# A change to a kernel

A Trainium2 kernel in raw Bass. Each change is traced through the code before it is run; then its result is given, and at the end why.

## The inputs

From the reference program:

~~~python
D_MODEL = 1024
BATCH = 1
SEQ = 256
DEPTH = 2
N_MIXERS = 2
Q_BLOCK = 128
ROPE_THETA = 10000.0
NORM_EPS = 1e-6
DIFF_HEAD_DIM = 64
DIFF_HEADS = D_MODEL // (2 * DIFF_HEAD_DIM)
DIFF_QK_WIDTH = DIFF_HEADS * 2 * DIFF_HEAD_DIM
DIFF_V_DIM = 2 * DIFF_HEAD_DIM
DIFF_V_WIDTH = DIFF_HEADS * DIFF_V_DIM
MLA_NOPE = 128
MLA_ROPE = 64
MLA_QK_DIM = MLA_NOPE + MLA_ROPE
MLA_V = 128
MLA_HEADS = D_MODEL // MLA_V
MLA_Q_LORA = 3 * D_MODEL // 8
MLA_KV_LORA = D_MODEL // 4
MLA_A_WIDTH = MLA_Q_LORA + MLA_KV_LORA + MLA_ROPE
N_GROUPS = 8
EXPERTS_PER_GROUP = 8
N_EXPERTS = N_GROUPS * EXPERTS_PER_GROUP
TOP_K = 2
EXPERT_FF = D_MODEL // 4
DEPTH_2 = 1
HEAD_DIM = 64
N_HEADS_SWA = D_MODEL // (2 * HEAD_DIM)
N_KV_SWA = max(1, N_HEADS_SWA // 4)
N_HEADS_FOX = D_MODEL // (2 * HEAD_DIM)
WINDOW = 128
BLOCK = 128
D_FF = ((8 * D_MODEL // 3 + 127) // 128) * 128
CONV_WIDTH = 3
EPS = 1e-6
NEG = -1e30
Q_A = N_HEADS_SWA * HEAD_DIM
KV_A = N_KV_SWA * HEAD_DIM
F_B = N_HEADS_FOX
def setup_inputs(seed=0):
    out = dict(first_inputs(seed))
    for name, value in second_inputs(seed + 1).items():
        if name != "x":
            out[name + "_2"] = value
    return out
def setup_inputs(seed=0):
    import zlib
    import numpy as np
    out = dict(_drawn_inputs(seed))
    spreads = {}
    factors = {'diff_lambda_k2': 4.106,
     'mla_q_a_norm': 5.603,
     'mla_kv_a_norm': 2.992,
     'mla_q_norm': 7.694,
     'mla_k_norm': 5.313,
     'moe_b_group': 3.882,
     'moe_b_expert': 3.93,
     'b_ada_2': 3.371,
     'g_attn_2': 7.717,
     'b_f_2': 3.42,
     'sinks_2': 170.309,
     'g_mlp_2': 4.803,
     'conv_b_2': 8.0}
    for name, (base, spread) in spreads.items():
        noise = np.random.default_rng([zlib.crc32(name.encode()), seed]).standard_normal(out[name].shape)
        drawn = base * np.exp(spread * noise) if base else spread * noise
        out[name] = __import__('jax').numpy.asarray(drawn.astype(out[name].dtype))
    for name, factor in factors.items():
        out[name] = (out[name] * factor).astype(out[name].dtype)
    return out
~~~

## The kernel

This version passes the check below. Parts that the changes do not touch are left out, as marked.

~~~python
import math
from contextlib import ExitStack
import numpy as np
import concourse.bass as bass
from concourse import mybir
ALU = mybir.AluOpType
ACT = mybir.ActivationFunctionType
F32 = mybir.dt.float32
I32 = mybir.dt.int32
AX = mybir.AxisListType.X
P = 128
S = 256
TT = S // P
D = 1024
DC = D // P
# ... lines 16 to 18 left out
NB = 512
# ... lines 20 to 32 left out
HEADS = 8
ROT = 64
MLA_Q, MLA_KV, MLA_QK, NOPE = 384, 256, 192, 128
# ... lines 36 to 39 left out
SPAN = 3 * P
# ... lines 41 to 71 left out
    before = (np.arange(P)[:, None] < np.arange(P)[None, :]).astype(np.float32)
# ... lines 73 to 77 left out
def build(nc, t, out):
    with ExitStack() as ctx:
# ... lines 80 to 86 left out
        def sem(name):
            return Signal(ctx.enter_context(nc.semaphore(name)))
        counted_up = {}
        def shared(kind, total):
            if kind not in counted_up:
                counted_up[kind] = [ctx.enter_context(nc.semaphore(kind)), 0]
            signal = Signal(*counted_up[kind])
            counted_up[kind][1] += total
            return signal
        X = sb("X", [P, TT, D])
        hn = sb("hn", [P, TT, D])
        hT = sb("hT", [P, DC, S])
        ring = sb("ring", [P, RING, UNIT])
        A = sb("A", [P, 8192])
        BC = sb("BC", [P, 10240])
        konst = sb("konst", [P, sum(KEPT.values())])
        pT = sb("pT", [P, 2 * SPAN])
        stat = sb("stat", [P, 512])
# ... lines 105 to 109 left out
        ident, ones, before = at["ident"], at["ones"], at["before"]
# ... lines 111 to 115 left out
        gains = sb("gains", [P, 2, 2, DC])
# ... lines 117 to 139 left out
        bank = [ctx.enter_context(nc.psum_tensor(f"bank{i}", [P, NB], F32)) for i in range(8)]
# ... lines 141 to 143 left out
        unit_done = sem("unit_done")
        dve_step, pool_step = sem("dve_step"), sem("pool_step")
# ... lines 146 to 169 left out
        def slot(u):
            s = units[u][2]
            return ring[:, s, :] if s < RING else BC[:, (s - RING) * UNIT:(s - RING + 1) * UNIT]
        def load_unit(sp, u):
            view, src, s, nth, earlier = units[u]
            if earlier is not None:
                sp.wait_ge(*unit_done(earlier + 1))
            sp.dma_start(view(slot(u)), src).then_inc(unit_full[s].sem, 16)
        def unit_here(pe, u):
            pe.wait_ge(*unit_full[units[u][2]](16 * units[u][3]))
        class Stage:
            tensor = vector = scalar = gpsimd = sync = staticmethod(lambda eng: None)
        def norm_stage(tile_ready, gain, shift=None, extra=(), late_root=False):
# ... lines 183 to 197 left out
            def scale(dve, tt):
# ... lines 199 to 212 left out
            def evac(eng, tt, scalar):
# ... lines 214 to 216 left out
                for k in range(4):
                    c = k + 4 * scalar
                    dst, ps = hT[:, c, tt * P:(tt + 1) * P], bank[4 + 2 * tt + scalar][:, k * P:(k + 1) * P]
# ... lines 220 to 235 left out
        def turned_tile(norm):
            def ready(pe, tt):
                if tt == 1:
                    norm.turn(pe, 1)
                norm.tile(pe, tt)
            return ready
        def close_tensor(pe, products, norm):
# ... lines 243 to 250 stand in the diff
            norm.evac(dve, 0, 0)
            products.add(dve, 1, 1)
            norm.scale(dve, 1)
            norm.evac(dve, 1, 0)
        def close_scalar(act, norm):
# ... lines 256 to 263 stand in the diff
            products.add(dve, 1, 1)
            norm.evac(dve, 1, 0)
        def close_tensor_short(pe, products, norm):
# ... lines 267 to 270 left out
        class OutStage:
# ... lines 272 to 284 left out
            def evac_heads(self, eng, tt, g):
                eng.wait_ge(*self.turned(2 * tt + g + 1))
                dst = hT[:, 4 * g:4 * g + 4, tt * P:(tt + 1) * P]
                ps = self.turn_bank(tt, g)[:, :].rearrange("p (c s) -> p c s", c=4)
# ... lines 289 to 297 left out
            def heads_in(self, pe, tt, c):
                pe.wait_ge(*(self.out_v if c >= 4 else self.out_a)(tt + 1))
            def pieces(self, pe, first, last):
# ... lines 301 to 306 stand in the diff
                                         stop=(c == DC - 1))
                    if c == DC - 1:
                        i.then_inc(self.summed.sem, 1)
            def product(self, pe, n):
                for u, view, cn, _ in self.blocks[n][1]:
# ... lines 312 to 317 left out
                    i.then_inc(unit_done.sem, 1)
            def add(self, dve, tt, n):
                if tt == 0:
                    dve.wait_ge(*self.summed(n + 1))
                else:
                    dve.wait_ge(*unit_done(self.blocks[n][1][-1][0] + 1))
                self.add_to(tt, n, bank[2 * (1 - tt) + n][:, :]).then_inc(self.added.sem, 1)
            def ready(self, eng, tt):
                eng.wait_ge(*self.added(2 * (tt + 1)))
            def tensor(self, pe, i, heads_ready):
                if self.heads_norm:
                    if i == HEADS - 1:
# ... lines 330 to 336 stand in the diff
                        self.turn_heads(pe, 0, 1, heads_ready)
                    counts = (0, 2, 2, 2, 2, 2, 2, 2)
                if i >= HEADS:
                    self.pieces(pe, sum(counts[:i - HEADS]), sum(counts[:i - HEADS + 1]))
                if i == 2 * HEADS - 1:
                    self.turn_heads(pe, 1, 0, heads_ready)
                    self.left = sum(counts)
# ... lines 344 to 346 left out
            def scalar(self, act, i):
                if i == (HEADS - 1 if self.heads_norm else HEADS):
                    self.evac_heads(act, 0, 0)
                if i == 2 * HEADS - 1:
                    self.evac_heads(act, 1, 0)
            def vector(self, dve, i):
                if self.heads_norm:
                    if i in (HEADS - 2, 2 * HEADS - 2):
                        self.heads_norm(dve, i // HEADS, 0)
                    if i == HEADS + 1:
# ... lines 357 to 362 stand in the diff
                self.evac_heads(dve, 1, 1)
        def project_stage(name, ready, lhs, blocks, evac, fold=None, sbanks=(0, 1, 2, 3)):
            st = Stage()
            copied = shared("product_copied", TT * len(blocks))
            def ps(n, tt):
# ... lines 368 to 370 left out
            def tensor(pe):
                for n, (w, parts) in enumerate(blocks):
                    if n >= 2:
                        pe.wait_ge(*copied(2 * (n - 1)))
                    total = sum(p[2] for p in parts)
                    for tiles in ([(0,), (1,)] if n == 0 else [(0, 1)]):
                        if n == 0:
                            ready(pe, tiles[0])
                        seen = 0
                        for u, view, cn, keep in parts:
                            unit_here(pe, u)
                            for tt in tiles:
                                for c in range(cn):
                                    i = nc.tensor.matmul(ps(n, tt)[:, 0:w], lhs(seen + c, tt), view(slot(u))[:, c, :],
                                                         start=(seen + c == 0), stop=(seen + c == total - 1))
                            seen += cn
                            if tiles[-1] == 1:
                                i.then_inc((unit_done if not keep else kept[0]).sem, 1)
# ... lines 389 to 395 left out
            def block_ready(eng, n):
                if n in kept_of:
                    eng.wait_ge(*kept[0](kept_of[n]))
                else:
                    eng.wait_ge(*unit_done(last_unit(n) + 1))
            def drain(eng):
                for n, (w, parts) in enumerate(blocks):
                    block_ready(eng, n)
                    for tt in range(TT):
                        evac(eng, n, tt, ps(n, tt)[:, 0:w]).then_inc(copied.sem, 1)
                    if fold:
                        fold(eng, n)
            st.tensor, st.drain, st.copied = tensor, drain, copied
# ... lines 409 to 423 left out
        def turn_stage(name, ready, jobs, scalar_only=False, fill_ready=None, bank0=4):
# ... lines 425 to 431 left out
            def tensor(pe):
                ready(pe)
                for f, fill in enumerate(fills):
                    if f >= 2:
                        left(pe, f - 2)
                    if fill_ready:
                        fill_ready(pe, f)
                    for k, (src, w, dst, scale) in enumerate(fill):
                        for tt in range(TT):
                            i = nc.tensor.transpose(bank[bank0 + f % 2][0:w, k * S + tt * P:k * S + (tt + 1) * P],
                                                    src(tt), ident)
                    i.then_inc(turned.sem, 1)
            def evac(eng, scalar):
                for f, fill in enumerate(fills):
# ... lines 446 to 448 left out
                    for k, (src, w, dst, scale) in enumerate(fill):
                        ps = bank[bank0 + f % 2][0:w, k * S:(k + 1) * S]
# ... lines 451 to 459 left out
            def vector(dve):
                evac(dve, False)
            def scalar(act):
                evac(act, True)
            def done(eng):
                eng.wait_ge(*out_v(by_scalar.count(False)))
                eng.wait_ge(*out_a(by_scalar.count(True)))
            st.tensor, st.vector, st.scalar, st.ready = tensor, vector, scalar, done
# ... lines 468 to 474 stand in the diff
            outs = 1 if mix else maps
            scored, masked, maxed = (shared("head_scored", maps * items), shared("head_masked", maps * items),
                                     shared("head_maxed", TT * sink))
            exped, mixed, turned = (shared("head_exped", items), shared("head_mixed", items if mix else 0),
                                    shared("head_turned", items))
            copied, summed, stored = (shared("head_copied", items), shared("head_summed", items),
# ... lines 481 to 489 left out
            def tensor(pe):
                ready(pe)
                def score(i):
# ... lines 493 to 498 stand in the diff
                            x = nc.tensor.matmul(scores(i, m)[:, 0:w], q(tt), k(0, w), start=(j == 0),
                                                 stop=(j == len(pairs) - 1))
                        x.then_inc(scored.sem, 1)
                def turn(i):
                    tt, h, w = place(i)
                    pe.wait_ge(*(mixed if mix else exped)(i + 1))
                    if i >= 1:
                        pe.wait_ge(*copied(i))
# ... lines 507 to 511 left out
                def sum_v(i):
                    tt, h, w = place(i)
                    pe.wait_ge(*copied(i + 1))
# ... lines 515 to 521 left out
                                                 start=(j == 0), stop=(j == tt))
                    x.then_inc(summed.sem, 1)
                for i in range(ahead):
# ... lines 525 to 538 stand in the diff
            def heads_out(eng, tt, g):
                if heads_ready:
                    heads_ready(eng, tt, g)
                else:
                    eng.wait_ge(*stored(HEADS * tt + 4 * g + 4))
            def vector(dve):
# ... lines 545 to 589 left out
                for i in range(items):
                    if i >= 1:
                        store(i - 1)
                    if i + 2 < items:
# ... lines 594 to 599 stand in the diff
            def scalar(act):
                def exps(i):
                    tt, h, w = place(i)
                    if h < sink:
                        act.wait_ge(*maxed(sink * tt + h + 1))
                    for m in range(maps):
                        if h >= sink:
                            act.wait_ge(*masked(maps * i + m + 1))
                        x = nc.scalar.activation(SC[:, i % 3, m, 0:w], SC[:, i % 3, m, 0:w], ACT.Exp, scale=-1.0,
                                                 bias=nmax[:, i % 3, m:m + 1], accum_out=den[:, i % 3, m:m + 1])
                    if h < sink:
                        x = nc.scalar.activation(dsink[:, i % 3, :], dsink[:, i % 3, :], ACT.Exp)
                    x.then_inc(exped.sem, 1)
                def copy(i):
                    tt, h, w = place(i)
                    act.wait_ge(*turned(i + 1))
                    if i >= 3:
                        act.wait_ge(*summed(i - 2))
                    nc.scalar.activation(turned_p[:, i % 3, 0:outs * w], turn_bank[:, 0:outs * w],
                                         ACT.Copy).then_inc(copied.sem, 1)
                exps(0)
                exps(1)
                for i in range(items):
                    copy(i)
                    if i + 2 < items:
# ... lines 625 to 630 stand in the diff
                    out.scalar(act, i)
                if squares:
                    act.wait_ge(*stored(items))
                    squares(act, items - 1)
# ... lines 635 to 639 left out
        def start_sync(sp):
            def ld(dst, src, signal=loaded):
                sp.dma_start(dst, src).then_inc(signal.sem, 16)
# ... lines 643 to 655 stand in the diff
            for k, name in enumerate(("q1", "k1", "q2", "k2")):
                ld(BC[:, k * ROT:(k + 1) * ROT], t["diff_lambda_" + name][0].partition_broadcast(P))
            ld(ccol, t["c_2"].rearrange("a (p c) -> p (a c)", c=DC))
            ld(subln, t["diff_subln"].rearrange("a p -> p a"))
# ... lines 660 to 666 left out
            for layer in range(2):
                ld(router_b[:, layer, 0:GROUPS], t["moe_b_group"][layer].partition_broadcast(P))
                ld(router_b[:, layer, GROUPS:], t["moe_b_expert"][layer].partition_broadcast(P))
            ld(gains2[:, 0, :], t["g_attn_2"].rearrange("(p c) -> p c", c=DC))
# ... lines 671 to 680 stand in the diff
        lam_exp = sem("lam_exp")
# ... lines 682 to 688 stand in the diff
            have_small(dve)
            l = BC[:, 0:4 * ROT].rearrange("p (k d) -> p k d", k=4)
            pr = BC[:, 4 * ROT:6 * ROT].rearrange("p (k d) -> p k d", k=2)
# ... lines 692 to 713 left out
        def setup_scalar(act):
# ... lines 715 to 717 left out
            nc.scalar.activation(csig, ccol, ACT.Exp, scale=-1.0).then_inc(lam_exp.sem, 1)
# ... lines 719 to 724 left out
        def square_qk(act, n):
            if n >= 4:
                return
            for tt in range(TT):
                j = 2 * n + tt
                act.wait_ge(*p1.copied(j + 1))
                if j >= 2:
                    act.wait_ge(*p1_ss(j - 1))
                nc.scalar.activation(sq1[:, j % 2, :], qkv[:, tt, n * NB:(n + 1) * NB], ACT.Square).then_inc(p1_sq.sem, 1)
# ... lines 734 to 744 left out
        def rope_vector(dve):
# ... lines 746 to 759 left out
            nc.vector.tensor_copy(stat[:, 8:9], stat[:, 64:65]).then_inc(p1_qk.sem, 1)
        def rope_gpsimd(pool):
            for j in range(8):
# ... lines 763 to 765 left out
                nc.gpsimd.tensor_tensor(stat[:, b:b + 8], stat[:, 96:104], half[:, 0:8], ALU.pow).then_inc(p1_rs.sem, 1)
# ... lines 767 to 774 left out
        class Conditioning:
# ... lines 776 to 787 left out
            def tensor(self, pe, h):
                for g, c, u in self.jobs[h]:
                    if c == 0 and g > self.g0:
                        pe.wait_ge(*self.copied(g - self.g0))
                    unit_here(pe, u)
                    for q in range(4):
                        i = nc.tensor.matmul(self.bank[32 * q:32 * q + 32, :], cond_c[:, c:c + 1].broadcast_to([P, 32]),
                                             slot(u)[:, q * NB:(q + 1) * NB], start=(c == 0), stop=(c == DC - 1))
                    i.then_inc(unit_done.sem, 1)
            def scalar(self, act, h):
                for g, c, u in self.jobs[h]:
                    if c < DC - 1:
                        continue
                    j = g - self.g0
                    act.wait_ge(*unit_done(u + 1))
                    if g > 0:
                        act.wait_ge(*self.stored(16 * j))
                    nc.scalar.activation(modrow[:, :], self.bank[:, :], ACT.Copy).then_inc(self.copied.sem, 1)
                    act.wait_ge(*self.copied(j + 1))
                    act.dma_start(mod_dram[g * UNIT:(g + 1) * UNIT].rearrange("(q n) -> q n", q=4),
                                  modrow[0:P:32, :]).then_inc(self.stored.sem, 16)
            def bank_read(self, eng):
                eng.wait_ge(*self.copied(self.total))
            def ready(self, eng):
                eng.wait_ge(*self.stored(16 * self.total))
# ... lines 813 to 832 left out
        def sub_norm(dve, tt, g):
            first = HEADS * tt + 4 * g
# ... lines 835 to 850 left out
        a1 = attention_stage("a1", a1_ready, [diff_head(h) for h in range(HEADS)], ROT ** -0.5, causal_bias, o1,
                             filler=cond1, mix=True, squares=sub_squares,
                             heads_ready=lambda eng, tt, g: eng.wait_ge(*n_out(2 * tt + g + 1)))
        def moe(layer, name, x_ready, x_free, filler, after_norm=None):
# ... lines 855 to 1086 left out
            def product(pe, tt, nb):
                nc.tensor.matmul(bank[2 * tt + nb][:, :], share[:, tt * P:(tt + 1) * P], yrow[:, nb * NB:(nb + 1) * NB],
                                 start=False, stop=True).then_inc(summed.sem, 1)
            def add(dve, tt, nb):
                dve.wait_ge(*summed(2 * tt + nb + 1))
                xs = X[:, tt, nb * NB:(nb + 1) * NB]
                nc.vector.tensor_tensor(xs, xs, bank[2 * tt + nb][:, :], ALU.add).then_inc(added.sem, 1)
# ... lines 1094 to 1279 left out
            def scalar(act):
                for tt in range(TT):
                    act.wait_ge(*nrm.rooted(tt + 1))
                    nc.scalar.activation(tokens_by_channel[:, tt, :, :], X[:, tt, :].rearrange("p (j c) -> p c j", c=DC),
                                         ACT.Copy, scale=nrm.rstd[:, tt:tt + 1]).then_inc(hn_ready.sem, 1)
# ... lines 1285 to 1287 left out
                nc.scalar.activation(stat[:, 9:10], half[:, 0:1], ACT.Copy).then_inc(f_down.sem, 1)
                def tokens(b):
                    act.wait_ge(*gathered(b + 1))
                    for c in range(4, DC):
                        i = nc.scalar.activation(xg[:, c, :], TOKENS[1][:, (c - 4) * P:(c - 3) * P], ACT.Identity,
                                                 scale=gain[:, c:c + 1])
# ... lines 1294 to 1297 left out
                def block(b, m, kind, following, i=None):
                    act.wait_ge(*after_gates(m, kind))
                    nc.scalar.activation(eb[:, 0, :], GATE[:, 0:FF], ACT.Exp, scale=-1.0).then_inc(exped.sem, 1)
# ... lines 1301 to 1307 left out
                    nc.scalar.activation(yrow[:, NB:D], SIDE[1][:, :], ACT.Copy).then_inc(rows_a.sem, 1)
# ... lines 1309 to 1315 left out
                with act.If(over > 0):
                    with act.Fori(0, E * WINDOWS) as n:
                        act.wait_ge(*f_up(n + 1))
                        nc.scalar.activation(eb[0:CAP, 0, :], GATE[0:CAP, 0:FF], ACT.Exp, scale=-1.0).then_inc(f_exp.sem, 1)
                        act.wait_ge(*f_turned(n + 1))
                        copy_hidden(CAP).then_inc(f_hT.sem, 1)
            def sync(sp):
                def load(m, w, expert, i=None):
                    u = base + m
                    s, earlier = units[u][2], units[u][4]
                    if m < RING or i is not None or m >= RING + EXTRA:
                        sp.wait_ge(*unit_done(earlier + 1 if i is None else i * (12 * PER) + (earlier + 1)))
                    expert_src = w[bass.ds(expert, 1), :, :].rearrange("e (p c) n -> p (e c n)", p=P)
                    sp.dma_start(slot(u), expert_src).then_inc(unit_full[s].sem, 16)
# ... lines 1330 to 1342 left out
                sp.wait_ge(*ordered(1))
# ... lines 1344 to 1376 left out
        m1 = moe(0, "m1", o1.ready, a1.ready, cond2)
        m1_units = (m1_base, m1_base + 3 * E)
        n2 = norm_stage(m1.ready, gains[:, 0, 1, :], late_root=True)
        A_WIDTH = MLA_Q + MLA_KV + ROT
        def copy_a(eng, n, tt, ps):
# ... lines 1382 to 1388 stand in the diff
            act.wait_ge(*pa.copied(2 * k + 2))
            for tt in range(TT):
                nc.scalar.activation(BC[:, k * 1024 + tt * 512:k * 1024 + tt * 512 + b - a], hn[:, tt, a:b], ACT.Square,
                                     accum_out=stat[:, 64 + 2 * k + tt:65 + 2 * k + tt]).then_inc(a_sq.sem, 1)
        pa = project_stage("pa", turned_tile(n2), hT_lhs, square_units(t["mla_w_a"][0], A_WIDTH), copy_a, latent_scalar)
        def latent_gpsimd(pool):
# ... lines 1395 to 1425 stand in the diff
        kv_src = t["mla_w_kvb"][0].rearrange("(p c) n -> p c n", c=2)
        kv_blocks = []
# ... lines 1428 to 1432 left out
        def q_left(pe, tt):
            pe.wait_ge(*pq.copied(8))
# ... lines 1435 to 1442 left out
        def heads_scalar(act, items):
            for j in items:
                x, qk, tt = l_items[j]
                act.wait_ge(*l_pe(2))
                act.wait_ge(*(pkv if qk else pq).copied(j % 8 // 2 * 2 + 2))
# ... lines 1448 to 1452 left out
        def heads_gpsimd(pool):
            for j in range(len(l_items)):
# ... lines 1455 to 1458 left out
                nc.gpsimd.tensor_tensor(stat[:, b:b + n], mean, half[:, 0:n], ALU.pow).then_inc(l_rs.sem, 1)
# ... lines 1460 to 1485 left out
        def l_turn(name, x, k, **how):
# ... lines 1487 to 1490 left out
            return turn_stage(name, lambda pe: pe.wait_ge(*l_qk(8 * k + 8)), jobs, **how)
        t4q = l_turn("t4q", q_l, 0, scalar_only=True)
        t4k = l_turn("t4k", k_l, 1, bank0=6)
        def rotary_zero_gpsimd(pool):
            m1.ready(pool, 1)
            pool.wait_ge(*n2.rooted(TT))
            nc.gpsimd.memset(BC[ROT:P, 16 * S:32 * S], 0.0).then_inc(pe_zeroed.sem, 1)
# ... lines 1498 to 1509 left out
        m2 = moe(1, "m2", o2.ready, a2.ready, cond3, lambda pool: conditioning_gpsimd(pool))
# ... lines 1511 to 1529 left out
        n3 = norm_stage(m2.ready, modc[:, 1, :], shift=modc[:, 0, :], extra=[(mod_ready, 1)])
        z = A[:, 0:TT * HYB_IN].rearrange("p (t n) -> p t n", t=TT)
        QA, KA, VA, QB, KB, VB, FB = 0, 512, 640, 768, 1280, 1792, 2304
        in_src = t["w_in_2"].rearrange("(p c) n -> p c n", c=DC)
        def wide_unit(a):
            return a.rearrange("p (c n) -> p c n", c=DC)
# ... lines 1536 to 1544 left out
        pz = project_stage("pz", turned_tile(n3), hT_lhs, z_blocks, copy_z)
        kT = BC[:, 0:6 * S].rearrange("p (j s) -> p j s", s=S)
        qT = BC[:, 6 * S:14 * S].rearrange("p (j s) -> p j s", s=S)
        turned_units = [kv_unit] + [z_unit(col) for col in (QA, QA + 2 * P, QB, QB + 2 * P, KB, KB + 2 * P)]
# ... lines 1549 to 1572 stand in the diff
                for kv in range(2):
                    for side in range(2):
                        i = copy(kT[side * ROT:(side + 1) * ROT, kv, :], ps[kv * ROT:(kv + 1) * ROT, 0:S])
            elif f <= 4:
                i = copy(qT[:, 2 * (f - 1):2 * f, :], pairs)
            else:
                i = copy(kT[:, 2 * (f - 4):2 * (f - 4) + 2, :], pairs)
            i.then_inc((z_out_a if f % 2 else z_out_v).sem, 1)
# ... lines 1581 to 1590 left out
        def tables_gpsimd(pool):
            m2.ready(pool, 1)
            pool.wait_ge(*n3.rooted(TT))
            pool.dma_start(upto, later["upto"]).then_inc(table3.sem, 16)
            pool.dma_start(dist, later["dist"]).then_inc(table3.sem, 16)
        def forget_vector(dve):
            dve.wait_ge(*pz.copied(2))
# ... lines 1598 to 1612 left out
            nc.vector.tensor_copy(fT, bank[7][0:HEADS, 0:S]).then_inc(fx_rows.sem, 1)
            channels_evac(dve, 4)
            for b in range(4):
# ... lines 1616 to 1622 stand in the diff
            act.wait_ge(*fx(2))
            nc.scalar.activation(f_abs, f_abs, ACT.Ln).then_inc(fx_log.sem, 1)
        def forget_sums(pe):
# ... lines 1626 to 1636 left out
        def forget_spread(pe):
            pe.wait_ge(*fx_rows(1))
            for h in range(HEADS):
                i = nc.tensor.matmul(bank[4 + h // 2][:, (h % 2) * S:(h % 2 + 1) * S],
                                     ident[0:HEADS, h:h + 1].broadcast_to([HEADS, P]), fT, start=True, stop=True)
                if h % 2:
# ... lines 1643 to 1650 stand in the diff
            k0 = h // 2 if h < SWA_PAIRS else 2 + h - SWA_PAIRS
            def part(m):
                a, b = m * ROT, (m + 1) * ROT
# ... lines 1654 to 1659 left out
        pT3 = BC[:, 14 * S:20 * S]
        hbias = BC[:, 20 * S:24 * S].rearrange("p (b m s) -> p b m s", b=2, m=2)
        def bias_gpsimd(pool):
            pool.wait_ge(*fx_out(4))
            pool.wait_ge(*table3(32))
            for i in range(TT * HEADS):
                tt, h = i // HEADS, i % HEADS
                if i >= 2:
                    pool.wait_ge(*a3.masked(2 * i - 2))
# ... lines 1669 to 1679 left out
                    nc.gpsimd.tensor_tensor(own, own, at["causal"][:, 0:P], ALU.add).then_inc(bias_ready.sem, 1)
        def bias3(i, m, dve):
# ... lines 1682 to 1690 stand in the diff
            m = (2, 5)[k]
            pool.dma_start(gate_rows[k], mod_dram[m * D:(m + 1) * D].partition_broadcast(P)).then_inc(gate_in[k].sem, 16)
            pool.dma_start(gate_bias[k], t["b_ada_2"][m * D:(m + 1) * D].partition_broadcast(P)).then_inc(gate_in[k].sem, 16)
        def gate_vector(dve, k):
            dve.wait_ge(*gate_in[k](32))
            dv.done(nc.vector.tensor_tensor(gate_rows[k], gate_rows[k], gate_bias[k], ALU.add))
# ... lines 1697 to 1709 stand in the diff
        up_src = t["w_up_2"].rearrange("(p c) n -> p c n", c=DC)
        down_src = t["w_down_2"].rearrange("(c p) n -> p c n", p=P)
        up_units = [[plan(lambda a: a.rearrange("p (c n) -> p c n", c=DC), up_src[:, :, c0 + j * 256:c0 + (j + 1) * 256])
                     for c0 in (DFF, 0)] for j in range(PAIRS)]
        down_units = [plan(lambda a: a.rearrange("p (c n) -> p c n", c=2), down_src[:, 2 * j:2 * j + 2, :])
# ... lines 1715 to 1721 stand in the diff
        ev = A[:, 5120:5632].rearrange("p (b s) -> p b s", b=2)
        raw_copied, raw_used, g_conv, g_exp, hid3 = (sem("raw_copied"), sem("raw_used"), sem("g_conv"), sem("g_exp"),
# ... lines 1724 to 1730 stand in the diff
            pool.dma_start(cw_rows[:, 3, :], t["conv_b_2"].rearrange("(b p) -> b p", p=P)).then_inc(cw_in.sem, 16)
        def gate2_gpsimd(pool):
            o3.ready(pool, 1)
            gate_gpsimd(pool, 1)
            pool.dma_start(g_fin, t["g_final_2"].partition_broadcast(P)).then_inc(fin_in.sem, 16)
        def mlp_tensor(pe):
# ... lines 1737 to 1741 left out
            for j in range(PAIRS):
                for h in range(2):
# ... lines 1744 to 1756 left out
                    i.then_inc(unit_done.sem, 1)
# ... lines 1758 to 1772 left out
        def mlp_scalar(act):
            for j in range(PAIRS):
                for h in range(2):
                    n = 2 * j + h
                    act.wait_ge(*unit_done(up_units[j][h] + 1))
                    if j >= 2:
                        act.wait_ge(*raw_used(n - 3))
                    nc.scalar.activation(raw[:, j % 2, h, :], bank[n % 4][:, :], ACT.Copy).then_inc(raw_copied.sem, 1)
                act.wait_ge(*g_conv(j + 1))
                nc.scalar.activation(ev, yv[:, 0, :, :], ACT.Exp, scale=-1.0).then_inc(g_exp.sem, 1)
        def mlp_vector(dve):
# ... lines 1784 to 1787 left out
            for j in range(PAIRS):
                for h in range(2):
# ... lines 1790 to 1803 left out
                    if h == 0:
                        dve.wait_ge(*raw_used(2 * j + 1))
                        nc.vector.tensor_copy(stat[:, 14:15], stat[:, 64:65]).then_inc(g_conv.sem, 1)
# ... lines 1807 to 1819 left out
        last_sq, last_rs, result = shared("sum_sq", 2), shared("sum_rs", 2), sem("result")
        def last_scalar(act):
            for tt in range(TT):
                act.wait_ge(*out_added(2 * tt + 2))
                nc.scalar.activation(hn[:, tt, :], X[:, tt, :], ACT.Square,
                                     accum_out=stat[:, tt:tt + 1]).then_inc(last_sq.sem, 1)
# ... lines 1826 to 1839 left out
        def _(sp):
# ... lines 1841 to 1849 left out
            for tt in range(TT):
                sp.wait_ge(*result(tt + 1))
                sp.dma_start(out[0, tt * P:(tt + 1) * P, :], hn[:, tt, :]).then_inc(final_out.sem, 16)
            sp.wait_ge(*final_out(16 * TT))
        @block.gpsimd
        def _(pool):
# ... lines 1856 to 1861 left out
            n2.root(pool)
            rotary_zero_gpsimd(pool)
            latent_gpsimd(pool)
            heads_gpsimd(pool)
# ... lines 1866 to 1873 stand in the diff
        @block.scalar
        def _(act):
            for tt in range(TT):
                n1.square(act, tt)
# ... lines 1878 to 1885 left out
            pa.drain(act)
# ... lines 1887 to 1892 left out
            close_scalar(act, m2.norm)
            m2.scalar(act)
# ... lines 1895 to 1901 stand in the diff
            mlp_scalar(act)
            last_scalar(act)
# ... lines 1904 to 1909 stand in the diff
            rope_vector(dve)
            t1.vector(dve)
# ... lines 1912 to 1920 stand in the diff
            a2.vector(dve)
# ... lines 1922 to 1936 stand in the diff
            a1.tensor(pe)
            close_tensor(pe, o1, m1.norm)
            m1.tensor(pe)
# ... lines 1940 to 1961 left out
def kernel(**inputs):
# ... lines 1963 to 1966 left out
    for name in INPUTS:
        a = np.ascontiguousarray(inputs[name])
        arrays["in_" + name] = a
        tensors[name] = nc.dram_tensor("in_" + name, a.shape, mybir.dt.from_np(a.dtype), kind="ExternalInput").ap()
    arrays["in_constants"] = shape_constants()
    tensors["constants"] = nc.dram_tensor("in_constants", arrays["in_constants"].shape, F32,
# ... lines 1973 to 1977 left out
~~~

## The check

Each version is built for the chip and then run in the instruction-level simulator with its race detector on. The run must end, and the outputs must be finite and agree with the reference within bounds. A version can fail by a data race, a semaphore race, a deadlock, NaN or inf, wrong values, a read of memory that it has not written, or a refusal by the build. The simulator fills memory that was never written with NaN and refuses most reads of bytes that still belong to an earlier tile.

## Change 1, to the kernel above

~~~diff
--- before.py
+++ after.py
@@ -243,8 +243,9 @@
             products.product(pe, 0)
             norm.turn(pe, 0)
             products.product(pe, 1)
-        def close_vector(dve, products, norm):
-            products.add(dve, 0, 0)
+        def close_vector(dve, products, norm, first_added=True):
+            if not first_added:
+                products.add(dve, 0, 0)
             products.add(dve, 0, 1)
             norm.scale(dve, 0)
             products.add(dve, 1, 0)
@@ -256,8 +257,9 @@
             for tt in range(TT):
                 norm.square(act, tt)
                 norm.evac(act, tt, 1)
-        def close_vector_late(dve, products, norm):
-            products.add(dve, 0, 0)
+        def close_vector_late(dve, products, norm, first_added=True):
+            if not first_added:
+                products.add(dve, 0, 0)
             products.add(dve, 0, 1)
             products.add(dve, 1, 0)
             norm.evac(dve, 0, 0)
@@ -301,6 +303,8 @@
                 for k in range(first, last):
                     g, n, c = k // 8, k // 4 % 2, 4 * (k // 8) + k % 4
                     self.heads_in(pe, 0, c)
+                    if n:
+                        self.heads_in(pe, 0, DC - 1)
                     u, view = self.blocks[n][1][g][0:2]
                     unit_here(pe, u)
                     i = nc.tensor.matmul(bank[2 + n][:, :], hT[:, c, 0:P], view(slot(u))[:, c % 4, :], start=(c == 0),
@@ -330,7 +334,7 @@
                         self.turn_heads(pe, 0, 0, heads_ready)
                     if i == HEADS + 2:
                         self.turn_heads(pe, 0, 1, heads_ready)
-                    counts = (0, 0, 0, 3, 3, 3, 2, 1)
+                    counts = (2, 2, 0, 2, 2, 2, 1, 1)
                 else:
                     if i == HEADS:
                         self.turn_heads(pe, 0, 0, heads_ready)
@@ -357,6 +361,8 @@
                         self.heads_norm(dve, 0, 1)
                 if i == (HEADS + 2 if self.heads_norm else HEADS):
                     self.evac_heads(dve, 0, 1)
+                if i == 2 * HEADS - 1:
+                    self.add(dve, 0, 0)
             def vector_end(self, dve):
                 if self.heads_norm:
                     self.heads_norm(dve, 1, 1)
@@ -468,7 +474,7 @@
             return st
         SC = BC[:, 8192:8192 + 6 * S].rearrange("p (b m s) -> p b m s", b=3, m=2)
         def attention_stage(name, ready, heads, scale, bias, out, filler=None, mix=False, sink=0, squares=None,
-                            turned_in=pT, heads_ready=None):
+                            turned_in=pT, heads_ready=None, beside=None):
             st = Stage()
             items = TT * HEADS
             maps = len(heads[0][0])
@@ -493,6 +499,8 @@
                     tt, h, w = place(i)
                     if i >= ahead:
                         pe.wait_ge(*masked(maps * (i - ahead + 1)))
+                    if beside:
+                        beside.keys_ready(pe, i)
                     for m in range(maps):
                         pairs = heads[h][0][m]
                         for j, (q, k) in enumerate(pairs):
@@ -525,14 +533,18 @@
                     score(i)
                 if filler:
                     filler.tensor(pe, 0)
+                if beside:
+                    beside.tensor(pe, 0)
                 for i in range(items):
                     if i + ahead < items:
                         score(i + ahead)
                     turn(i)
                     if filler and i + 1 < HEADS:
                         filler.tensor(pe, i + 1)
-                    if filler and i + 1 == HEADS:
+                    if filler and i == HEADS + 2:
                         filler.bank_read(pe)
+                    if beside:
+                        beside.tensor(pe, i + 1)
                     out.tensor(pe, i, heads_out)
                     sum_v(i)
                 out.tensor_end(pe, heads_out)
@@ -594,6 +606,8 @@
                         mask(i + 2)
                     if i + 1 < items:
                         weigh(i + 1)
+                    if beside:
+                        beside.vector(dve, i)
                     out.vector(dve, i)
                 store(items - 1)
                 out.vector_end(dve)
@@ -625,6 +639,8 @@
                         exps(i + 2)
                     if filler and i < HEADS:
                         filler.scalar(act, i)
+                    if beside:
+                        beside.scalar(act, i)
                     if squares and i >= 1:
                         act.wait_ge(*stored(i))
                         squares(act, i - 1)
@@ -643,13 +659,15 @@
                 if signal is loaded:
                     n_loaded[0] += 16
             x = t["x"][0].rearrange("(t p) d -> p t d", p=P)
-            for tt in range(TT):
-                ld(X[:, tt, :], x[:, tt, :], x_in[tt])
-            ld(ident, t["constants"][:, 0:P], first)
+            ld(ident, t["constants"][:, 0:P], x_in[0])
+            ld(X[:, 0, :], x[:, 0, :], x_in[0])
             ld(gains[:, 0, :, :], t["attn_norm"].rearrange("l (p c) -> p l c", c=DC), first)
-            ld(gains[:, 1, :, :], t["ffn_norm"].rearrange("l (p c) -> p l c", c=DC), first)
-            for u in range(4):
+            for u in range(2):
                 load_unit(sp, u)
+            ld(X[:, 1, :], x[:, 1, :], x_in[1])
+            for u in range(2, 4):
+                load_unit(sp, u)
+            ld(gains[:, 1, :, :], t["ffn_norm"].rearrange("l (p c) -> p l c", c=DC))
             ld(konst[:, P:], t["constants"][:, P:sum(KEPT.values())])
             ld(BC[:, 384:384 + ROT], t["diff_q_norm"][0].partition_broadcast(P))
             ld(BC[:, 448:448 + ROT], t["diff_k_norm"][0].partition_broadcast(P))
@@ -671,10 +689,11 @@
             ld(gains2[:, 1, :], t["g_mlp_2"].rearrange("(p c) -> p c", c=DC))
             ld(f_bias, t["b_f_2"].partition_broadcast(P))
             assert n_loaded[0] == N_SMALL
-        N_SMALL = 16 * 23
+        N_SMALL = 16 * 24
         first = sem("first")
-        N_FIRST = 16 * 3
+        N_FIRST = 16
         x_in = [sem(f"x_in{tt}") for tt in range(TT)]
+        cleared = sem("cleared")
         w_in = t["diff_w_in"][0]
         in_blocks = square_units(w_in, 3072)
         set_up = sem("set_up")
@@ -682,7 +701,7 @@
         lam_dot = sem("lam_dot")
         def have_small(eng):
             eng.wait_ge(*loaded(N_SMALL))
-        n1 = norm_stage(lambda eng, tt: eng.wait_ge(*x_in[tt](16)), gains[:, 0, 0, :], extra=[(first, N_FIRST)],
+        n1 = norm_stage(lambda eng, tt: eng.wait_ge(*x_in[tt](16 * (2 - tt))), gains[:, 0, 0, :], extra=[(first, N_FIRST)],
                         late_root=True)
         qkv = A[:, 0:TT * 3072].rearrange("p (t n) -> p t n", t=TT)
         def setup_vector(dve):
@@ -1382,7 +1401,7 @@
             n2.have_root(eng)
             return nc.scalar.activation(hn[:, tt, n * NB:n * NB + ps.shape[1]], ps, ACT.Copy, scale=n2.rstd[:, tt:tt + 1])
         pe_zeroed = sem("pe_zeroed")
-        a_sq, a_rs, a_scaled = shared("sum_sq", 4), shared("sum_rs", 2), shared("sum_out", 2)
+        a_sq, a_rs = shared("sum_sq", 4), shared("sum_rs", 2)
         a_parts = [(0, MLA_Q), (MLA_Q, MLA_Q + MLA_KV)]
         def latent_scalar(act, k):
             a, b = a_parts[k]
@@ -1395,31 +1414,28 @@
             pool.wait_ge(*pe_zeroed(1))
             for k, (a, b) in enumerate(a_parts):
                 pool.wait_ge(*a_sq(2 * k + 2))
-                r = stat[:, 72 + 2 * k:74 + 2 * k]
+                r = stat[:, 448 + 2 * k:450 + 2 * k]
                 po.done(nc.gpsimd.tensor_scalar(r, stat[:, 64 + 2 * k:66 + 2 * k], 1.0 / (b - a), EPS, ALU.mult, ALU.add))
                 nc.gpsimd.tensor_tensor(r, r, half[:, 0:TT], ALU.pow).then_inc(a_rs.sem, 1)
-        def latent_vector(dve):
-            for k, (a, b) in enumerate(a_parts):
-                dve.wait_ge(*a_rs(k + 1))
-                for tt in range(TT):
-                    i = nc.vector.tensor_scalar(hn[:, tt, a:b], hn[:, tt, a:b], stat[:, 72 + 2 * k + tt:73 + 2 * k + tt],
-                                                None, ALU.mult)
-                i.then_inc(a_scaled.sem, 1)
         cT = BC[:, 8192:8192 + 5 * S].rearrange("p (c s) -> p c s", c=5)
-        t3 = turn_stage("t3", lambda pe: pe.wait_ge(*a_scaled(1)),
+        t3 = turn_stage("t3", lambda pe: pe.wait_ge(*pa.copied(2)),
                         [(lambda tt, c=c: hn[:, tt, c:MLA_Q:3], P, cT[:, c, :], mla_gain[:, c:c + 1]) for c in range(3)] +
                         [(lambda tt, c=c: hn[:, tt, MLA_Q + c:MLA_Q + MLA_KV:2], P, cT[:, 3 + c, :],
                           mla_gain[:, 3 + c:4 + c]) for c in range(2)],
-                        fill_ready=lambda pe, f: pe.wait_ge(*a_scaled(1 if f == 0 else 2)))
+                        fill_ready=lambda pe, f: pe.wait_ge(*pa.copied(2 if f == 0 else 4)))
         q_l = A[:, 0:3072].rearrange("p (t h d) -> p t h d", t=TT, h=HEADS)
         k_l = A[:, 3072:6144].rearrange("p (t h d) -> p t h d", t=TT, h=HEADS)
         v_l = A[:, 6144:8192].rearrange("p (t h d) -> p t h d", t=TT, h=HEADS)
         def copy_q(eng, n, tt, ps):
-            return nc.scalar.activation(q_l[:, tt, 2 * n:2 * n + 2, :], ps.rearrange("p (h d) -> p h d", h=2), ACT.Copy)
+            eng.wait_ge(*a_rs(1))
+            return nc.scalar.activation(q_l[:, tt, 2 * n:2 * n + 2, :], ps.rearrange("p (h d) -> p h d", h=2), ACT.Copy,
+                                        scale=stat[:, 448 + tt:449 + tt])
         def copy_kv(eng, n, tt, ps):
             kv = ps.rearrange("p (h d) -> p h d", h=2)
-            nc.scalar.activation(k_l[:, tt, 2 * n:2 * n + 2, 0:NOPE], kv[:, :, 0:NOPE], ACT.Copy)
-            return nc.scalar.activation(v_l[:, tt, 2 * n:2 * n + 2, :], kv[:, :, NOPE:], ACT.Copy)
+            eng.wait_ge(*a_rs(2))
+            r = stat[:, 450 + tt:451 + tt]
+            nc.scalar.activation(k_l[:, tt, 2 * n:2 * n + 2, 0:NOPE], kv[:, :, 0:NOPE], ACT.Copy, scale=r)
+            return nc.scalar.activation(v_l[:, tt, 2 * n:2 * n + 2, :], kv[:, :, NOPE:], ACT.Copy, scale=r)
         pq = project_stage("pq", lambda pe, tt: t3.ready(pe), lambda c, tt: cT[:, c, tt * P:(tt + 1) * P],
                            square_units(t["mla_w_qb"][0], 1536, kc=3, per=3, nb=2 * MLA_QK), copy_q,
                            lambda act, n: heads_scalar(act, (2 * n, 2 * n + 1)))
@@ -1549,24 +1565,49 @@
         z_out_v, z_out_a = sem("z_out_v"), sem("z_out_a")
         def z_left(eng, f):
             eng.wait_ge(*(z_out_a if f % 2 else z_out_v)(f // 2 + 1))
+        def channel_bank(f):
+            return bank[(2, 3, 0, 1, 2, 3, 2)[f]]
+        def channel_block(pe, f, b):
+            u = turned_units[f]
+            unit_here(pe, u)
+            w = wide_unit(slot(u))
+            for c in range(DC):
+                i = nc.tensor.matmul(channel_bank(f)[:, b * S:(b + 1) * S], w[:, c, b * P:(b + 1) * P],
+                                     hT[:, c, :], start=(c == 0), stop=(c == DC - 1))
+            if f == 0 or b == 1:
+                i.then_inc(unit_done.sem, 1)
         def channels_tensor(pe):
-            for f, u in enumerate(turned_units):
+            for f in range(5):
                 if f < 4:
                     pe.wait_ge(*pz.copied(4 if f < 2 else 6))
                 else:
                     z_left(pe, f - 4)
-                unit_here(pe, u)
-                w = wide_unit(slot(u))
                 for b in range(1 if f == 0 else 2):
-                    for c in range(DC):
-                        i = nc.tensor.matmul(bank[(2 + f) % 4][:, b * S:(b + 1) * S], w[:, c, b * P:(b + 1) * P],
-                                             hT[:, c, :], start=(c == 0), stop=(c == DC - 1))
-                i.then_inc(unit_done.sem, 1)
+                    channel_block(pe, f, b)
                 if f in (2, 3, 4):
                     (forget_sums, forget_turn, forget_spread)[f - 2](pe)
+        class ForgetKeys:
+            def tensor(self, pe, i):
+                if i < 4:
+                    f = 5 + i // 2
+                    if i % 2 == 0:
+                        z_left(pe, f - 4 if f == 5 else 4)
+                    channel_block(pe, f, i % 2)
+            def scalar(self, act, i):
+                if i == 0:
+                    channels_evac(act, 5)
+            def vector(self, dve, i):
+                if i == 2:
+                    channels_evac(dve, 6)
+            def keys_ready(self, pe, h):
+                if h == SWA_PAIRS:
+                    z_left(pe, 5)
+                if h == SWA_PAIRS + 2:
+                    z_left(pe, 6)
+        forget_keys = ForgetKeys()
         def channels_evac(eng, f):
             eng.wait_ge(*unit_done(turned_units[f] + 1))
-            ps = bank[(2 + f) % 4]
+            ps = channel_bank(f)
             copy = (lambda dst, src: nc.scalar.activation(dst, src, ACT.Copy)) if f % 2 else nc.vector.tensor_copy
             pairs = ps[:, :].rearrange("p (j s) -> p j s", j=2)
             if f == 0:
@@ -1616,7 +1657,6 @@
                 dve.wait_ge(*fx_spread(b + 1))
                 nc.vector.tensor_copy(fk[:, 2 * b:2 * b + 2, :], bank[4 + b][:, :].rearrange("p (h s) -> p h s", h=2)
                                       ).then_inc(fx_out.sem, 1)
-            channels_evac(dve, 6)
         def forget_scalar(act):
             act.wait_ge(*fx(1))
             nc.scalar.activation(f_abs, f_abs, ACT.Exp, scale=-1.0).then_inc(fx_exp.sem, 1)
@@ -1643,8 +1683,8 @@
                     i.then_inc(fx_spread.sem, 1)
         def z_ready(pe):
             pe.wait_ge(*pz.copied(6))
-            z_left(pe, 5)
-            z_left(pe, 6)
+            z_left(pe, 3)
+            z_left(pe, 4)
             pe.wait_ge(*fx_out(4))
         SWA_PAIRS = HEADS // 2
         def head_pair(h):
@@ -1682,9 +1722,9 @@
             dve.wait_ge(*bias_ready(2 * i + m + 1))
             return hbias[:, i % 2, m, 0:P * (i // HEADS + 1)]
         gate_in = [sem("gate1_in"), sem("gate2_in")]
-        gate_rows = [A[:, 0:D], A[:, 5632:5632 + D]]
-        gate_bias = [A[:, D:2 * D], A[:, 6656:6656 + D]]
-        scratch = [A[:, 2048:3072], BC[:, 7168:8192]]
+        gate_rows = [BC[:, 6144:6144 + D], A[:, 5632:5632 + D]]
+        gate_bias = [BC[:, 7168:7168 + D], BC[:, 6144:6144 + D]]
+        scratch = [(pT[:, 0:NB], A[:, 7568:7568 + NB]), (BC[:, 7168:7168 + NB], BC[:, 7680:7680 + NB])]
         g_fin = A[:, 0:D]
         fin_in = sem("fin_in")
         def gate_gpsimd(pool, k):
@@ -1697,13 +1737,13 @@
         def gated(k):
             def add(tt, n, ps):
                 xs = X[:, tt, n * NB:(n + 1) * NB]
-                product = scratch[k][:, n * NB:(n + 1) * NB]
+                product = scratch[k][n]
                 dv.done(nc.vector.tensor_tensor(product, ps, gate_rows[k][:, n * NB:(n + 1) * NB], ALU.mult))
                 return nc.vector.tensor_tensor(xs, xs, product, ALU.add)
             return add
         o3 = OutStage(square_units(t["w_out_2"], D, order="(c p)"), gated(0))
         a3 = attention_stage("a3", z_ready, [head_pair(h) for h in range(HEADS)], ROT ** -0.5, bias3, o3, sink=SWA_PAIRS,
-                             turned_in=pT3)
+                             turned_in=pT3, beside=forget_keys)
         n4 = norm_stage(o3.ready, modc[:, 3, :], shift=modc[:, 2, :])
         FB_ = DFF // P
         PAIRS = FB_ // 2
@@ -1715,7 +1755,7 @@
                       for j in range(PAIRS)]
         hidT3 = BC[:, 0:FB_ * S].rearrange("p (b s) -> p b s", b=FB_)
         cw3 = BC[:, 5632:5632 + 4 * 2 * FB_].rearrange("p (k b) -> p k b", k=4)
-        cw_rows = BC[0:2 * FB_, 6144:6144 + 4 * P].rearrange("p (k c) -> p k c", k=4)
+        cw_rows = BC[0:2 * FB_, 9728:9728 + 4 * P].rearrange("p (k c) -> p k c", k=4)
         cw_in, cw_turned3, cw_out = sem("cw_in"), sem("cw_turned3"), sem("cw_out")
         raw = A[:, 2048:4096].rearrange("p (j h n) -> p j h n", j=2, h=2)
         yv = A[:, 4096:5120].rearrange("p (h b s) -> p h b s", h=2, b=2)
@@ -1724,7 +1764,7 @@
                                                      sem("hid3"))
         down_done, out_added = sem("down_done"), sem("out_added")
         def gate1_gpsimd(pool):
-            a3.ready(pool)
+            m2.ready(pool, 1)
             gate_gpsimd(pool, 0)
             for k in range(3):
                 pool.dma_start(cw_rows[:, k, :], t["conv_w_2"][k].rearrange("(b p) -> b p", p=P)).then_inc(cw_in.sem, 16)
@@ -1866,8 +1906,8 @@
             m2.gpsimd(pool)
             n3.root(pool)
             tables_gpsimd(pool)
+            gate1_gpsimd(pool)
             bias_gpsimd(pool)
-            gate1_gpsimd(pool)
             n4.root(pool)
             gate2_gpsimd(pool)
             last_gpsimd(pool)
@@ -1895,7 +1935,7 @@
             close_scalar(act, n3)
             pz.drain(act)
             forget_scalar(act)
-            for f in (1, 3, 5):
+            for f in (1, 3):
                 channels_evac(act, f)
             a3.scalar(act)
             close_scalar(act, n4)
@@ -1904,6 +1944,7 @@
         @block.vector
         def _(dve):
             dv.eng = dve
+            nc.vector.memset(hT[:, 0:2, :], 0.0).then_inc(cleared.sem, 1)
             for tt in range(TT):
                 n1.evac(dve, tt, 0)
             setup_vector(dve)
@@ -1912,9 +1953,8 @@
             a1.vector(dve)
             close_vector_late(dve, o1, m1.norm)
             m1.vector(dve)
-            close_vector_late(dve, m1, n2)
+            close_vector_late(dve, m1, n2, first_added=False)
             fold_rope(1)
-            latent_vector(dve)
             t3.vector(dve)
             heads_vector(dve)
             t4k.vector(dve)
@@ -1922,15 +1962,17 @@
             close_vector_late(dve, o2, m2.norm)
             m2.vector(dve)
             conditioning_vector(dve)
-            close_vector(dve, m2, n3)
+            close_vector(dve, m2, n3, first_added=False)
             forget_vector(dve)
+            gate_vector(dve, 0)
             a3.vector(dve)
-            gate_vector(dve, 0)
             close_vector(dve, o3, n4)
             mlp_vector(dve)
         @block.tensor
         def _(pe):
-            pe.wait_ge(*first(N_FIRST))
+            pe.wait_ge(*cleared(1))
+            for _ in range(2):
+                nc.tensor.matmul(bank[7][:, :], hT[:, 0, 0:P], hT[:, 0:2, :].rearrange("p c s -> p (c s)"), start=True, stop=True)
             n1.turn(pe, 0)
             p1.tensor(pe)
             t1.tensor(pe)
~~~

### Trace

1. Hunks in order.
 - `close_vector`, `close_vector_late`: skip `add(0, 0)` unless `first_added=False`.
 - `pieces`: an extra `heads_in(pe, 0, 7)` for n=1 (bank 3).
 - `counts`: (0,0,0,3,3,3,2,1) becomes (2,2,0,2,2,2,1,1).
 - `OutStage.vector`: `add(dve, 0, 0)` at i=15.
 - `attention_stage`: `beside` hooks; `bank_read` moves from i=7 to i=10.
 - Start loads: `ident` on `x_in[0]`, `gains[:, 1]` on `loaded`, `N_SMALL` 384, `N_FIRST` 16, new `cleared`.
 - Latents: `latent_vector` and `a_scaled` go; rstd at stat 448..451 becomes a scale in `copy_q` and `copy_kv`.
 - Channels: blocks f=5,6 run inside a3, f=6 in bank 2.
 - Gates: `gate_rows`, `gate_bias`, `scratch`, `cw_rows` move; `gate1_gpsimd` and `gate_vector(dve, 0)` go before a3.
 - Block heads: a memset and two matmuls into bank 7.

2. Is every first addition made exactly once? o1, o2 and o3 get it at i=15 of their attention. m1 and m2 have no attention loop and are called with `first_added=False`. Each stage still makes four `added` increments.

3. Can `add(0, 0)` at i=15 be served? It waits `summed(1)`, raised at c=7, n=0, which is k=11. With heads_norm the sums are 2,4,4,6,8,10,11,12, so PE i=15 runs `pieces(11, 12)`. The total was 12 before and `left` stays 12. Without heads_norm the total is 14 and k=11 falls at i=14. PE reaches k=11 without needing `store(15)`, which DVE does later. No cycle.

4. Are the earlier pieces safe? k=0 at i=8 waits `out_a(1)`, from ACT's `evac_heads(0, 0)` at i=7, after the PE turned that half at i=7. k=4 at i=11 now waits `out_v(1)`, given by DVE at i=10. Before `out_v(1)`, DVE i=10 needs `store(9)`, `mask(12)`, `weigh(11)` and `turned(2)`; PE gives the last at i=10. The wait closes.

5. `bank_read` at i=10 precedes `out.tensor(10)`, where `turn_heads(0, 1)` runs. Does anything at i=7..9 touch the conditioning bank? Pieces 0..3 use bank 2. The conditioning bank and `turn_bank` definitions are left out. The new n=1 guard suits a second turn in bank 3, but the assignment cannot be settled here. It remains a risk.

6. Start. `x_in[0]` collects 16+16=32 and `16 * (2 - tt)` asks 32, then 16 for tile 1. Both full counts are awaited, so sharing leaves no partial-count ambiguity. `loaded` gains one transfer: 23+1=24, matching the assertion. The PE no longer waits `first`; `ident` is covered only if `turn` calls `tile_ready` on the PE, a left-out line. A later reader of `gains[:, 1]` is m1's norm; DVE has passed `have_small` in `setup_vector`, and ACT's path to that norm follows many DVE increments.

7. Warm-up matmuls. `hT[:, 0:2, :]` is zeroed, then `cleared(1)`. lhsT is [128,128], rhs [128,512] contiguous, output exactly one fp32 bank. Could DVE's n1 evacuation overwrite hT under the read? It waits for a turn issued after these matmuls, and the Trainium skill's TensorE page says matmuls complete in program order. Bank 7 is rewritten later by the same engine.

8. Latents. Row scaling commutes with the channel gain and the product, so q = r·((c·g)W); k and v alike, before head norms. The pe part is outside 0:640. t3 fill 0 reads columns below 384, from block 0: `pa.copied(2)`. Fills 1 and 2 reach 639, in block 1: `pa.copied(4)`. `copy_q` waits `a_rs(1)`, `copy_kv` `a_rs(2)`. ACT makes all `a_sq` in `pa.drain` before `pq.drain`, so no cycle. The removed chain also ordered `pe_zeroed`; Pool's `latent_gpsimd` waits it before `a_rs`, which `copy_q` awaits. The scale is an fp32 [P,1] column, legal on ScalarE. Columns 448..451 fit in 512; other users are left out.

9. Channels in a3. f=5 in bank 3 waits `z_left(1)`, the bank's prior user f=1. f=6 in bank 2 waits `z_left(4)`, prior user f=4. `tensor(0)` does f=5 b=0, `tensor(1)` b=1 and unit_done; `tensor(2)`, `tensor(3)` do f=6. `unit_done` keeps unit order, because pieces do not increment it.

10. Deadlock? ACT i=0 evacuates f=5 after `copy(0)` and `exps(2)`; PE i=0 supplies `tensor(1)` without that evacuation. With `ahead`=3, `score(4)` at PE i=1 waits `z_out_a(3)`: f=1,3,5. DVE i=2 evacuates f=6 after PE i=2's `tensor(3)`. `score(6)` at PE i=3 waits `z_out_v(4)`: f=0,2,4,6. DVE i=2 needs `summed(2)` from PE i=1 and scores already issued. The order closes, and `ahead`=2 only delays scores.

11. Do the keys match? f=5 writes kT 2:4, heads 4 and 5; f=6 writes 4:6, heads 6 and 7. Guards at h=4 and h=6 fit. Tile 1's items come later on the same PE queue. hT is overwritten by head evacuation only from i=8 on, after a later PE transpose. `z_ready` waits `z_left(3)`, `z_left(4)` and `fx_out(4)`, covering f=0..4 and banks 4..7.

12. Gate memory. kT, qT, pT3, hbias end at BC 6144; SC is 8192..9727. Rows 6144..7167 and bias 7168..8191 fit between, and `cw_rows` 9728..10239 ends at the buffer's edge. Pool issues them after `m2.ready` and `n3.rooted`. Scratch is pT 0..511 and A 7568..8079; a3 turns into pT3, and z ends at 4624. The places of `fk`, `upto`, `dist` are left out.

13. Second gate. `gate_bias[1]` overwrites `gate_rows[0]` after `o3.ready(pool, 1)`, hence after all four additions. Its scratch at BC 7168..8191 and `hidT3` (to 5632), `cw3` (to 5808) are disjoint; `cw_rows`, now at 9728, does not sit under the bias.

14. DVE waits `gate_in[0](32)` after `forget_vector`; Pool issues gate 1 before `bias_gpsimd`'s wait for `fx_out(4)`. No cycle. The full counts land before `gate_vector` reads.

15. Weighing. No printed line yields a fault. The riskiest new access is bank 3 written by piece k=4 at i=11 beside the head evacuation; `self.heads_in(pe, 0, DC - 1)` closes it. What remains is placement in unseen lines, where a race would be the likeliest failure. The forecast is a pass.

Verdict before the run: it passes the check (chance of passing: 80 in 100).

### Result

The version passed the check. It also gave the right result on a Trainium2 chip.

## Why change 1 passed

A near version failed with a data race:

~~~text
RaceCondition: Single-core race (core 0)
READ(A) without proper synchronization with prior op WRITE(A) which is DVE instruction #1269, but this READ is only synchronized with DVE instructions through #1268.
Prior Instruction I-5122 : DVE TensorTensor wait:S[block_summed]>=5 out=[dt.float32@A_set+2048:[[8192, 128], [1, 512]]] in=[dt.float32@bank2_set:[[512, 128], [1, 512]], dt.float32@BC_set+6144:[[10240, 128], [1, 512]]] op=AluOpType.mult  update:S[dve_step]++1
[cut]
~~~

From that version to this one:

~~~diff
--- before.py
+++ after.py
@@ -1725,5 +1725,5 @@
         gate_rows = [BC[:, 6144:6144 + D], A[:, 5632:5632 + D]]
         gate_bias = [BC[:, 7168:7168 + D], BC[:, 6144:6144 + D]]
-        scratch = [A[:, 2048:3072], BC[:, 7168:8192]]
+        scratch = [(pT[:, 0:NB], A[:, 7568:7568 + NB]), (BC[:, 7168:7168 + NB], BC[:, 7680:7680 + NB])]
         g_fin = A[:, 0:D]
         fin_in = sem("fin_in")
@@ -1738,5 +1738,5 @@
             def add(tt, n, ps):
                 xs = X[:, tt, n * NB:(n + 1) * NB]
-                product = scratch[k][:, n * NB:(n + 1) * NB]
+                product = scratch[k][n]
                 dv.done(nc.vector.tensor_tensor(product, ps, gate_rows[k][:, n * NB:(n + 1) * NB], ALU.mult))
                 return nc.vector.tensor_tensor(xs, xs, product, ALU.add)
~~~

The change moves o3's `self.add(dve, 0, 0)` to i=15, while a3 still runs. A then still holds z, columns 0 to 4623, because `z` takes two rows of 2312 floats. The gated addition first writes a product into scratch. `scratch = [(pT[:, 0:NB], A[:, 7568:7568 + NB]), ...]` puts the n=0 product in pT, which a3 does not use for its turned weights (`turned_in=pT3`), and the n=1 product above z.

The near version wrote it to A[2048:2560]. The message names that write: a DVE multiply of bank2 by BC+6144, to A+2048, 512 wide. Those columns overlap tile 0's z from 2048 to 2311, including VB values up to 2303, and tile 1's first 248 columns. The write itself waits only for the block sum; PE's `sum_v(15)` follows `out.tensor(15)`. The reader is not named, but is likely one of the last `sum_v` matmuls.

In the kernel before the change, `products.add(dve, 0, 0)` ran in `close_vector`, after `vector_end` had waited for the last heads' turn, so the same scratch was free. The rule comes from the code and the message: a scratch is free only when its last reader is ordered before the write.

The trace in hindsight. The forecast was right. Step 12 decided it: pT 0 to 511 and A 7568 to 8079 lie outside z, which ends at 4624, and a3 turns into pT3. It did not say that the move of the addition to i=15 is what makes A 2048 unsafe, and step 15 named bank 3 as the riskiest access instead. Steps 5, 6, 8 and 12 leaned on left-out lines: the conditioning and turn banks, `tile_ready` on the PE, other stat readers, and the places of `fk`, `upto` and `dist`. Step 10 traced `ahead`=3, and only asserted that `ahead`=2 delays scores. The pass shows that none of these broke this simulated run; the right result on the chip is reported separately.

To carry over. When an accumulation step is moved earlier into a stage that is still running, list every buffer it writes, temporary products included, and check each against what that stage's remaining instructions on other engines still read.
